# A change to a kernel

A Trainium2 kernel in Tile. Each change is traced through the code before it is run; then its result is given, and at the end why.

## The inputs

From the reference program:

~~~python
D_MODEL = 1024
BATCH = 1
SEQ = 512
DEPTH = 2
DEC_BATCH = 1
DEC_SEQ = 256
PAST_LEN = 128
N_META = 16
D_MIX = D_MODEL
A_WIDTH = 3 * D_MIX // 8
A_HEADS = 6
A_BLOCK = A_WIDTH // A_HEADS
CONV_WIDTH = 4
CONV_LEFT = 2
RG_C = 8.0
B_WIDTH = 3 * D_MIX // 8
B_HEADS = 6
B_HEAD_DIM = B_WIDTH // B_HEADS
HGRN_CHUNK = 64
C_WIDTH = D_MIX - A_WIDTH - B_WIDTH
C_GROUP = 16
C_GROUPS = C_WIDTH // C_GROUP
C_STATE = 64
D_FF = 4 * D_MODEL
EPS = 1e-6
IN_WIDTHS = (A_WIDTH, A_WIDTH, B_WIDTH, B_WIDTH, B_WIDTH, B_WIDTH, B_WIDTH, C_WIDTH)
D_IN = 2 * A_WIDTH + 5 * B_WIDTH + C_WIDTH
kernel_name = "hybrid_bidir_rglru_hgrn2_s5_encoder"
~~~

The reference program's inputs, by name, type and shape:

~~~text
x_prompt: float32 [1, 512, 1024]
x_sample: float32 [1, 256, 1024]
meta_tokens: float32 [16, 1024]
norm_mix: float32 [2, 1024]
w_in: float32 [2, 1024, 2944]
conv_w: float32 [2, 4, 384]
conv_b: float32 [2, 384]
rg_wr: float32 [2, 2, 6, 64, 64]
rg_br: float32 [2, 2, 384]
rg_wi: float32 [2, 2, 6, 64, 64]
rg_bi: float32 [2, 2, 384]
rg_lambda: float32 [2, 2, 384]
hgrn_lb_logits: float32 [2, 2, 384]
s5_a_re: float32 [2, 2, 16, 64]
s5_a_im: float32 [2, 2, 16, 64]
s5_log_dt: float32 [2, 2, 16]
s5_b_re: float32 [2, 2, 16, 64, 16]
s5_b_im: float32 [2, 2, 16, 64, 16]
s5_c_re: float32 [2, 2, 16, 16, 64]
s5_c_im: float32 [2, 2, 16, 16, 64]
s5_d: float32 [2, 256]
s5_glu_w: float32 [2, 256, 256]
s5_glu_b: float32 [2, 256]
mix_gain: float32 [2, 1024]
w_out: float32 [2, 1024, 1024]
norm_mlp: float32 [2, 1024]
w_up: float32 [2, 1024, 4096]
w_down: float32 [2, 4096, 1024]
norm_final: float32 [1024]
~~~

## The kernel

This version passes the check below. Parts that the changes do not touch are left out, as marked.

~~~python
import math
from contextlib import ExitStack, contextmanager
import numpy as np
import concourse.bass as bass
import concourse.tile as tile
from concourse import mybir
F32 = mybir.dt.float32
F32R = mybir.dt.float32r
BF16 = mybir.dt.bfloat16
I32 = mybir.dt.int32
AF = mybir.ActivationFunctionType
ALU = mybir.AluOpType
MULT, ADD, SUB = ALU.mult, ALU.add, ALU.subtract
D = 1024
KD = 8
META = 16
L = 2
DFF = 4096
DIN = 2944
EPS = 1e-6
NTB = 66
XA, GA, XQ, XI, XFF, XFB, XG, XU = 0, 384, 768, 1152, 1536, 1920, 2304, 2688
TWO_PI = 2 * math.pi
MAGIC = 12582912.0
C1 = 6.28125
C2 = float(np.float32(TWO_PI - C1))
C3 = float(TWO_PI - C1 - np.float64(np.float32(TWO_PI - C1)))
GELU_C = 0.044715
ORDER = "hi0 hc0 ri0 rc0 gh0 hf0 hi1 hc1 ri1 rc1 gh1 hf1 hi2 hc2 ri2 rc2 gh2 hf2 si0 sc0 si1 sc1 sf fA fB fC"
def ap(t, off, dims):
    a = t[:] if not isinstance(t, bass.AP) else t
    return bass.AP(a.tensor, a.offset + off, [list(a.ap[0])] + [list(d) for d in dims])
def flat(a):
    names = " ".join("abcdefg"[: len(a.shape) - 1])
    return a.rearrange(f"p {names} -> p ({names})") if len(a.shape) > 2 else a
class Shared:
    def __init__(self, ctx, tc, ins, outs):
        self.tc, self.nc = tc, tc.nc
        self.ins, self.outs = ins, outs
        pool = lambda n, **k: ctx.enter_context(tc.tile_pool(name=n, bufs=1, **k))
        self.cp = pool("c")
        self.dp = pool("dr", space=bass.MemoryType.DRAM)
        self.pp = pool("ps", space=bass.MemoryType.PSUM)
        self.banks = dict(mm=3, hb=3, rb=2)
        self.n = 0
        self.pc = {}
class Stream:
    def __init__(self, ctx, g, name, side, x, y, nx):
        self.g, self.name, self.side = g, name, side
        self.xin, self.yout, self.nx = x, y, nx
        self.T = META + 128 * nx
        self.NC, self.NCH = 2 * nx, self.T // 8
        self.CH = [META + 64 * k for k in range(self.NC)]
        self.halves = tuple((c, min(256 + META * (c == 0), self.T - c), c) for c in range(0, self.T, 256 + META)[: nx // 2]) if nx > 2 else ((0, self.T, 0),)
        self.halves_last = tuple((META + c, 256, c) for c in range(0, self.T - META, 256))
        self.wp = ctx.enter_context(self.tc.tile_pool(name=name + "_w", bufs=1))
        self.op = ctx.enter_context(self.tc.tile_pool(name=name + "_o", bufs=1))
        self.ready = {}
    def __getattr__(self, k):
        return getattr(self.g, k)
    @contextmanager
    def phase(self, name, tags, tmp, bank):
        with ExitStack() as st:
            self.gp = {t: st.enter_context(self.tc.tile_pool(name=f"{self.name}{name}_{t}", bufs=1, side=self.side, reuse_waits="tile")) for t in tags}
            self.tags, self.tmp, self.bank = tags, tmp, bank
            yield
    def _t(self, pool, shape, dt, tag, bufs):
        self.g.n += 1
        return pool.tile(list(shape), dt, tag=tag, name=f"{tag}_{self.g.n}", bufs=bufs)
    def c(self, shape, tag, dt=F32):
        return self._t(self.cp, shape, dt, tag, 1)
    def t(self, tag, shape=None, dt=F32):
        tag = tag or self.tmp
        shape = shape or (128, self.T)
        assert math.prod(shape[1:]) <= self.tags[tag][0], (tag, shape)
        return self._t(self.gp[tag], shape, dt, tag, self.tags[tag][1])
    def s(self, shape=None, dt=F32):
        return self.t(None, shape, dt)
    @contextmanager
    def using(self, tmp, bank):
        was = self.tmp, self.bank
        self.tmp, self.bank = tmp, bank
        yield
        self.tmp, self.bank = was
    def ps(self, tag=None):
        tag = tag or self.bank
        return self._t(self.pp, (128, 512), F32, tag, self.banks[tag])
    def dram(self, shape, tag):
        return self._t(self.dp, shape, F32, tag, 1)
    def buffers(self):
        self.pbd = self.c((128, self.NC, 2, 64), self.name + "pbd")
        self.nc.gpsimd.memset(flat(self.pbd[:]), 0.0)
        self.hdr = [self.dram((128, self.T), f"{self.name}h{k}") for k in range(KD)]
        self.ydr = [self.dram((128, self.T), f"{self.name}y{k}") for k in range(KD)]
    def setup(self):
        nc, g = self.nc, self.g
        ident = g.ident = self.c((128, 128), "ident")
        nc.vector.memset(ident[:], 1.0)
        nc.gpsimd.affine_select(out=ident[:], in_=ident[:], pattern=[[-1, 128]], compare_op=ALU.is_equal, fill=0.0, base=0, channel_multiplier=1)
        g.ones = self.c((128, 1), "ones")
        nc.vector.memset(self.ones[:], 1.0)
        g.bones = self.c((128, 128), "bones")
        nc.vector.memset(self.bones[:], 0.0)
        for h in range(2):
            nc.vector.memset(self.bones[h * 64 : h * 64 + 64, h * 64 : h * 64 + 64], 1.0)
        g.zb = self.c((1, 2), "zb", BF16)
        nc.vector.memset(self.zb[:], 0.0)
        g.consts = {}
        for n, v in (("eps", EPS), ("eps4", 4 * EPS), ("eps16", 16 * EPS), ("halfpi", math.pi / 2)):
            self.consts[n] = t = self.c((128, 1), "k_" + n)
            nc.vector.memset(t[:], v)
        a, b = self.s((128, 64), I32), self.s((128, 64), I32)
        nc.gpsimd.iota(a[:], pattern=[[0, 64]], base=0, channel_multiplier=1)
        nc.gpsimd.iota(b[:], pattern=[[1, 64]], base=0, channel_multiplier=0)
        nc.vector.tensor_scalar(out=a[:], in0=a[:], scalar1=63, scalar2=None, op0=ALU.bitwise_and)
        nc.vector.tensor_tensor(out=a[:], in0=a[:], in1=b[:], op=ALU.bitwise_xor)
        g.masks = {}
        for m in (1, 2, 4, 8, 16, 32):
            mk = self.c((128, 64), f"mk{m}", I32)
            nc.vector.tensor_scalar(out=b[:], in0=a[:], scalar1=2 * m - 0.5, scalar2=None, op0=ALU.is_lt)
            nc.vector.tensor_scalar(out=mk[:], in0=a[:], scalar1=m - 0.5, scalar2=None, op0=ALU.is_gt)
            nc.vector.tensor_tensor(out=mk[:], in0=mk[:], in1=b[:], op=MULT)
            self.masks[m] = mk
        g.eye2 = self.c((32, 16), "eye2")
        nc.vector.tensor_tensor(out=self.eye2[:], in0=ident[0:32, 0:16], in1=ident[0:32, 16:32], op=ADD)
        g.sdr = [
            dict(E=self.dram((4, 2, 128, 2, 2, 128), f"E{l}"), F=self.dram((4, 2, 128, 2, 2, 128), f"F{l}"), W=self.dram((8, 32, 240), f"W{l}"), TB=self.dram((8, 128, 2, 2, NTB), f"TB{l}"), r8=self.c((128, 16), f"r8{l}"))
            for l in range(L)
        ]
    def params(self):
        nc, g, ident = self.nc, self.g, self.ident
        I = self.ins
# ... lines 133 to 142 left out
        ps = self.ps()
# ... lines 144 to 151 left out
        ps = self.ps()
# ... lines 153 to 192 left out
        for n in ("rg_br", "rg_bi", "s5_glu_b"):
            a = self.pc[n]
            self.half[n] = t = self.c((128, a.shape[1]), "h_" + n)
            nc.vector.tensor_scalar(out=t[:], in0=a, scalar1=0.5, scalar2=None, op0=MULT)
    def gate_weights(self, l, i):
        gw = self.t("gw", (128, 2, 2, 128))
        self.nc.gpsimd.memset(flat(gw[:]), 0.0)
        for g, n in ((0, "rg_wr"), (1, "rg_wi")):
            for par in range(2):
                r = slice(par * 64, par * 64 + 64)
                self.nc.sync.dma_start(gw[r, :, g, r], self.ins[n][l, :, 2 * i + par].rearrange("d k j -> k d j"))
        return gw
    def columns(self, n, group, q=None):
        nc = self.nc
# ... lines 207 to 209 left out
        for name, pat in group:
            a = self.ins[name]
            a = a.rearrange("l d (gp g2) p -> (l d gp) (g2 p)", g2=2) if pat is None else a.rearrange(pat, p=128)
            (q or nc.sync).dma_start(r[off : off + a.shape[0], :], a)
            where[name] = (off, a.shape[0])
            off += a.shape[0]
        ps = self.ps()
        nc.tensor.transpose(ps[:, 0:off], r[0:off, :], self.ident[0:off, 0:off])
# ... lines 218 to 221 left out
    def load(self, first):
# ... lines 223 to 234 left out
        h = [self.t("h") for _ in range(KD)]
        self.x = [(self._t(self.op, (128, T), F32R, f"xh{k}", 1), self._t(self.op, (128, T), F32R, f"xl{k}", 1)) for k in range(KD)]
        stat = [self.ps("hb") for _ in self.halves]
        sq = self.c((128, 8), self.name + "sq")
        for b, (c0, w, _) in enumerate(self.halves):
# ... lines 240 to 248 left out
            for k in range(KD):
                ps = self.ps("mm")
# ... lines 251 to 255 left out
                gk = gain[:, k : k + 1]
                hi, lo = self.x[k]
                nc.scalar.activation(hi[:, sl], ps[:, 0:w], AF.Copy, scale=gk)
                nc.vector.scalar_tensor_tensor(out=lo[:, sl], in0=ps[:, 0:w], scalar=gk, in1=hi[:, sl].bitcast(F32), op0=MULT, op1=SUB)
                (nc.vector.tensor_copy, nc.scalar.copy)[k % 2](h[k][:, sl], ps[:, 0:w])
        if first:
            first.params()
        self.r1 = self._t(self.op, (128, T), F32, "r1", 1)
        self.rstd([(x[:, 0:w], c0, w) for x, (c0, w, _) in zip(stat, self.halves)], 1.0 / D, "eps", out=self.r1)
        for k in range(KD):
            nc.sync.dma_start(self.hdr[k][:], h[k][:])
    def final(self, m, t):
# ... lines 268 to 271 left out
                nc.sync.dma_start(self.gain[b][:], self.ins["norm_final"][b * 512 : b * 512 + 512].rearrange("(a f) -> a f", a=1).to_broadcast([128, 512]))
            self.done, self.early, self.sq = [], [], None
        self.done.append(t)
        was, self.sq = self.sq, self.s((128, n))
        nc.scalar.activation(self.sq[:], t[:], AF.Square)
        if 0 < m < KD - 1:
            nc.gpsimd.tensor_tensor(out=self.sq[:], in0=self.sq[:], in1=was[:], op=ADD)
        def turn(i, b):
            ps = self.ps("hb")
            for k in range(4):
                nc.tensor.transpose(ps[:, k * 128 : k * 128 + 128], self.done[4 * b + k][:, i * 128 : i * 128 + 128], self.ident[:])
            return ps
        def put(i, b, o):
            (nc.sync, nc.scalar)[b].dma_start(self.yout[0, i * 128 : i * 128 + 128, b * 512 : b * 512 + 512], o[:])
        if m == 3:
            for i in range(nt):
                o = self.t("t", (128, 512))
                nc.vector.tensor_tensor(out=o[:], in0=turn(i, 0)[:], in1=self.gain[0][:], op=MULT)
                self.early.append(o)
        if m == KD - 1:
            ps = self.ps("rb")
            for i in range(nt):
                for j, q in enumerate((was, self.sq)):
                    nc.tensor.matmul(ps[:, i : i + 1], q[:, i * 128 : i * 128 + 128], self.ones[:, 0:1], start=(j == 0), stop=(j == 1))
            st = self.t("t", (128, nt))
            nc.vector.tensor_scalar(out=st[:], in0=ps[:, 0:nt], scalar1=1.0 / D, scalar2=EPS, op0=MULT, op1=ADD)
            nc.vector.reciprocal(st[:], st[:])
            nc.scalar.activation(st[:], st[:], AF.Sqrt)
            for i in range(nt):
                r = st[:, i : i + 1]
                o = self.early[i]
                nc.scalar.activation(o[:], o[:], AF.Copy, scale=r)
                put(i, 0, o)
                o = self.t("t", (128, 512))
                nc.vector.scalar_tensor_tensor(out=o[:], in0=turn(i, 1)[:], scalar=r, in1=self.gain[1][:], op0=MULT, op1=MULT)
                put(i, 1, o)
    def split(self, k, y, gain, rs=None, n=None):
        nc, n = self.nc, n or self.T
        hi = self._t(self.op, (128, n), F32R, f"xh{k}", 1)
        lo = self._t(self.op, (128, n), F32R, f"xl{k}", 1)
        if rs is None:
            nc.scalar.activation(hi[:], y[:], AF.Copy, scale=gain)
            nc.vector.scalar_tensor_tensor(out=lo[:], in0=y[:], scalar=gain, in1=hi[:].bitcast(F32), op0=MULT, op1=SUB)
        else:
            nc.vector.scalar_tensor_tensor(out=y[:], in0=y[:], scalar=gain, in1=rs[:], op0=MULT, op1=MULT)
            nc.scalar.activation(hi[:], y[:], AF.Copy)
            nc.gpsimd.tensor_tensor(out=lo[:], in0=y[:], in1=hi[:].bitcast(F32), op=SUB)
        return hi, lo
    def sumsq(self, ys):
        nc = self.nc
        acc = None
        for y in ys:
            q = self.s()
            nc.scalar.activation(q[:], y[:], AF.Square)
            if acc is not None:
                nc.gpsimd.tensor_tensor(out=q[:], in0=q[:], in1=acc[:], op=ADD)
            acc = q
        return self.total(acc, self.halves)
    def total(self, acc, parts, w=None):
        out = []
        for c0, n, _ in parts:
            ps = self.ps()
            self.nc.tensor.matmul(ps[:, 0:n], ap(self.ones, 0, [[0, 128]]) if w is None else w[:], acc[:, c0 : c0 + n], start=True, stop=True)
            out.append((ps[:, 0:n], c0, n))
        return out
    def rstd(self, pss, scale, eps, out=None):
        r = out or self.s()
        for ps, c0, n in pss:
            self.nc.scalar.activation(r[:, c0 : c0 + n], ps, AF.Ln, scale=scale, bias=self.consts[eps][:])
        self.nc.scalar.activation(r[:], r[:], AF.Exp, scale=-0.5)
        return r
    def wsplit(self, raw):
        hi = self._t(self.wp, raw.shape, F32R, "wh", 2)
        lo = self._t(self.wp, raw.shape, F32R, "wl", 2)
        self.nc.scalar.activation(hi[:], raw, AF.Copy)
        self.nc.gpsimd.tensor_tensor(out=lo[:], in0=raw, in1=hi[:].bitcast(F32), op=SUB)
        return hi, lo
    def raw(self, shape):
        return self._t(self.wp, shape, F32, "wr", 3)
    def product(self, w, xs, halves, evac):
        nc = self.nc
        for b, (c0, n, o) in enumerate(halves):
            ps = self.ps("mm")
            last = len(xs) - 1
            for k, (xh, xl) in enumerate(xs):
                wh, wl = w[k]
                nc.tensor.matmul(ps[:, 0:n], wh, xh[:, c0 : c0 + n], start=(k == 0), stop=False)
                nc.tensor.matmul(ps[:, 0:n], wh, xl[:, c0 : c0 + n], start=False, stop=False)
                nc.tensor.matmul(ps[:, 0:n], wl, xh[:, c0 : c0 + n], start=False, stop=(k == last))
            evac(b, ps[:, 0:n])
    def fetch(self, name, l, c):
        key = name, l, c
        if key not in self.ready:
            raw = self.raw((128, KD, 128))
            self.nc.sync.dma_start(raw[:], self.ins[name][l].rearrange("(k p) f -> p k f", p=128)[:, :, c : c + 128])
            hi, lo = self.wsplit(raw[:])
            self.ready[key] = [(hi[:, k], lo[:, k]) for k in range(KD)]
        return self.ready[key]
    def project(self, l, cols, evacs):
        for c, ev in zip(cols, evacs):
            self.product(self.fetch("w_in", l, c), self.x, self.halves, ev)
    def scaled(self, out):
        def ev(b, ps):
            c0, n, _ = self.halves[b]
            sl = slice(c0, c0 + n)
            self.nc.vector.tensor_tensor(out=out[:, sl], in0=ps, in1=self.r1[:, sl], op=MULT)
        return ev
    def gelu(self, x):
        nc = self.nc
        u = self.s()
        nc.scalar.activation(u[:], x[:], AF.Square)
        nc.vector.scalar_tensor_tensor(out=u[:], in0=u[:], scalar=1.0 / GELU_C, in1=x[:], op0=ADD, op1=MULT)
        nc.scalar.activation(u[:], u[:], AF.Tanh, scale=math.sqrt(2.0 / math.pi) * GELU_C)
        nc.vector.scalar_tensor_tensor(out=x[:], in0=u[:], scalar=1.0, in1=x[:], op0=ADD, op1=MULT)
    def rglru_in(self, l, i):
        nc, T = self.nc, self.T
        xp = self.s((128, T + 3))
        for c0, n in ((0, 2), (T + 2, 1)):
            nc.gpsimd.memset(xp[:, c0 : c0 + n], 0.0)
        gw = self.gate_weights(l, i)
        def ev(b, ps):
            c0, n, _ = self.halves[b]
            nc.vector.tensor_tensor(out=xp[:, c0 + 2 : c0 + 2 + n], in0=ps, in1=self.r1[:, c0 : c0 + n], op=MULT)
        g = self.s()
        self.project(l, (XA + 128 * i, GA + 128 * i), (ev, self.scaled(g)))
        return xp, g, gw
    def rglru(self, l, i, xp, g, gw):
        nc, W = self.nc, self.T
        cw = lambda j: self.pc["conv_w"][:, (l * 4 + j) * 3 + i : (l * 4 + j) * 3 + i + 1]
        xc = self.s()
        nc.scalar.activation(xc[:], xp[:, 0:W], AF.Identity, scale=cw(0), bias=self.pc["conv_b"][:, l * 3 + i : l * 3 + i + 1])
        for j in range(1, 4):
            nc.vector.scalar_tensor_tensor(out=xc[:], in0=xp[:, j : j + W], scalar=cw(j), in1=xc[:], op0=MULT, op1=ADD)
        ts, aq = [], []
        for d in range(2):
            c = (l * 2 + d) * 3 + i
            col = lambda t: t[:, c : c + 1]
            t = [self.s((128, W)) for _ in range(2)]
            for gi, b in ((0, "rg_br"), (1, "rg_bi")):
                for c0, n, _ in self.halves:
                    ps = self.ps()
                    nc.tensor.matmul(ps[:, 0:n], gw[:, d, gi], xc[:, c0 : c0 + n], start=True, stop=True)
                    nc.scalar.activation(t[gi][:, c0 : c0 + n], ps[:, 0:n], AF.Tanh, scale=0.5, bias=col(self.half[b]))
            a, q = self.s((128, W)), self.s((128, W))
            nc.scalar.activation(a[:], t[0][:], AF.Exp, scale=col(self.sn4), bias=col(self.sn4))
            nc.scalar.activation(t[0][:], t[0][:], AF.Tanh, scale=col(self.sp4), bias=col(self.sp4))
            before = nc.scalar.activation(q[:], a[:], AF.Square)
            nc.vector.scalar_tensor_tensor(out=q[:], in0=q[:], scalar=1.0, in1=t[0][:], op0=ADD, op1=MULT)
            nc.vector.scalar_tensor_tensor(out=t[1][:], in0=t[1][:], scalar=1.0, in1=xc[:], op0=ADD, op1=MULT)
            ts.append(t)
            aq.append((a, q))
        self.gelu(g)
        hs = []
        for d in range(2):
            (a, q), t = aq[d], ts[d]
# ... lines 427 to 432 left out
            else:
                rev = lambda x: ap(x, W - 1, [[-1, W]])
                nc.vector.tensor_tensor_scan(out=rev(hh), data0=rev(a), data1=rev(q), initial=0.0, op0=MULT, op1=ADD)
            hs.append(hh)
        nc.gpsimd.tensor_tensor(out=hs[0][:], in0=hs[0][:], in1=hs[1][:], op=ADD)
        nc.vector.tensor_tensor(out=g[:], in0=g[:], in1=hs[0][:], op=MULT)
        return g
    def hgrn_in(self, l, i):
        nc, T = self.nc, self.T
        FP, K2, Q, V = self.t("hd", (128, 2, T)), self.t("hd", (128, 2, T)), self.s(), self.s()
        self.project(l, (XFF + 128 * i, XFB + 128 * i), [self.scaled(K2[:, d]) for d in range(2)])
        for d in range(2):
# ... lines 445 to 454 left out
    def to_tokens(self, src, dst, dstm):
        nc, w = self.nc, 128 * self.nx
        ps = self.ps()
        for k in range(self.nx):
            nc.tensor.transpose(ps[:, k * 128 : k * 128 + 128], src[:, META + 128 * k : META + 128 * k + 128], self.ident[:])
        pm, o = (ps, w) if w < 512 else (None, 0)
        if dstm is not None:
            pm = pm or self.ps()
            nc.tensor.transpose(pm[0:META, o : o + 128], src[:, 0:META], self.ident[:])
        nc.scalar.activation(flat(dst[:]), ps[:, 0:w], AF.Copy)
        if dstm is not None:
            nc.scalar.activation(dstm[:], pm[0:META, o : o + 128], AF.Copy)
# ... lines 467 to 484 left out
    def hgrn(self, l, FP, K2, Q, V):
        nc, tt, T, n = self.nc, self.nc.vector.tensor_tensor, self.T, self.NC
        VT, VTm = self.s((128, self.nx, 128)), self.t("hm", (META, 128))
        self.to_tokens(V, VT, VTm)
        K = self.s()
        tt(out=K[:], in0=K2[:, 0], in1=K2[:, 1], op=ADD)
        P, Pm = self.s((128, 128 * self.nx)), self.t("hn", (META, 2 * META))
        self.scores(K, Q, P, Pm, 0)
        QF = self.t("hd", (128, 2, T))
        tt(out=QF[:], in0=FP[:], in1=ap(Q, 0, [[0, 2], [1, T]]), op=MULT)
        for m in (1, 2, 4, 8, 16, 32):
# ... lines 496 to 505 left out
            self.scores(Km, Qm, P, Pm, m)
        tot = self.t("hn", (128, 2, n))
        nc.vector.tensor_copy(tot[:], ap(FP, META + 63, [[T, 2], [64, n]]))
        KT, KTm = [self.s((128, self.nx, 128)) for _ in range(2)], self.t("hm", (META, 128))
        for d in range(2):
            self.to_tokens(K2[:, d], KT[d], KTm if d == 0 else None)
        SB = self.t("hd", (128, 2, n, 64))
        for d in range(2):
            pss = [self.ps(), self.ps()]
            col = {}
            for k in range(n):
# ... lines 517 to 522 left out
                for h in range(2):
                    hs = slice(h * 64, h * 64 + 64)
                    nc.tensor.matmul(pss[par][hs, at : at + 64], kt[:, hs], vt[:, hs], start=True, stop=True)
            prev = None
            for k in range(n) if d == 0 else range(n - 1, -1, -1):
# ... lines 528 to 539 left out
        O = self.s()
        zero = lambda ps, w: nc.tensor.matmul(ps[:, 0:w], ap(self.zb, 0, [[0, 128]]), ap(self.zb, 0, [[0, w]]), start=True, stop=False, skip_group_check=True)
        mm = lambda out, w, x: nc.tensor.matmul(out, w, x, start=False, stop=False, skip_group_check=True)
        ps, mo = self.ps(), 64 * n
# ... lines 544 to 564 left out
        nc.scalar.activation(q[:], O[:], AF.Square)
        rs = self.rstd(self.total(q, self.halves, self.bones), 1.0 / 64, "eps")
        tt(out=O[:], in0=O[:], in1=rs[:], op=MULT)
        return O
    def hgrn_gate(self, l, i):
        nc = self.nc
        g, t = self.s(), self.s()
        self.project(l, [XG + 128 * i], [self.scaled(g)])
        nc.scalar.activation(t[:], g[:], AF.Tanh, scale=0.5)
        nc.vector.scalar_tensor_tensor(out=g[:], in0=t[:], scalar=1.0, in1=g[:], op0=ADD, op1=MULT)
        return g
    def s5_setup(self, l):
        nc, I, dr = self.nc, self.ins, self.sdr[l]
# ... lines 578 to 580 left out
        are, aim, dt = self.pc["s5_a_re"][:, ls], self.pc["s5_a_im"][:, ls], self.dt[:, ls]
        BRI = self.s((128, 2, 16, 16))
# ... lines 583 to 586 left out
        def sm(w):
            if pools[1] + w > 576:
                pools[:] = [self.s((128, 576)), 0]
            pools[1] += w
            return pools[0][:, pools[1] - w : pools[1]]
        def cmul(o, a, b, t, tt=tt):
            tt(out=t[0], in0=a[1], in1=b[1], op=MULT)
            tt(out=t[1], in0=a[0], in1=b[1], op=MULT)
            tt(out=o[1], in0=a[1], in1=b[0], op=MULT)
            tt(out=o[0], in0=a[0], in1=b[0], op=MULT)
            tt(out=o[0], in0=o[0], in1=t[0], op=SUB)
            tt(out=o[1], in0=o[1], in1=t[1], op=ADD)
# ... lines 599 to 614 left out
        PW = self.s((128, 2, 16, 9))
# ... lines 616 to 621 left out
        for _ in range(3):
# ... lines 623 to 640 left out
        ar1, be, den, t1 = sm(16), [sm(16), sm(16)], sm(16), sm(16)
# ... lines 642 to 673 left out
        CL = self.s((128, 4, 2, 64))
# ... lines 675 to 680 left out
        BD = [self.s((128, 2, 8, 32)) for _ in range(2)]
# ... lines 682 to 687 left out
        CT = self.s((128, 4, 128))
        ps = self.ps()
# ... lines 690 to 692 left out
        for qd in range(4):
            pt = self.ps()
            for d in range(2):
                g0 = 8 * d + 2 * qd
                pwr = lambda ri, n0, st, n: ap(PW, ri * 144 + g0 * 9 + n0, [[9, 2], [st, n], [0, 16]])
                EN, tE = self.s((128, 2, 2, 8, 16)), self.s((128, 2, 2, 8, 16))
                p = [pwr(i, 7 * d, 1 - 2 * d, 8) for i in range(2)]
                bb = [ap(BB, i * 256 + g0 * 16, [[16, 2], [0, 8], [1, 16]]) for i in range(2)]
                cmul([EN[:, i] for i in range(2)], bb, p, [tE[:, i] for i in range(2)])
                FN, tF = self.s((128, 2, 2, 9, 16)), [self.s((128, 2, 9, 16)) for _ in range(2)]
                p = [pwr(i, 8 * d, 1 - 2 * d, 9) for i in range(2)]
                ct = [ap(CT, (2 * d + i) * 128 + 2 * qd * 16, [[16, 2], [0, 9], [1, 16]]) for i in range(2)]
                cmul([FN[:, :, i] for i in range(2)], ct, p, [x[:] for x in tF], (nc.gpsimd if l == 0 else v).tensor_tensor)
                ps = self.ps()
                for g in range(2):
                    for ri in range(2):
                        nc.tensor.transpose(ps[:, (g * 2 + ri) * 128 : (g * 2 + ri) * 128 + 128], flat(EN[:, ri, g]), self.ident[:])
                ET = self.s((128, 2, 2, 128))
                for ri, sg in ((0, 1.0), (1, -1.0)):
                    nc.scalar.activation(ET[:, :, ri], ps[:].rearrange("p (g r f) -> p g r f", g=2, r=2)[:, :, ri], AF.Copy, scale=sg)
                nc.sync.dma_start(dr["E"][qd, d].rearrange("p g r f -> p (g r f)"), flat(ET[:]))
                nc.sync.dma_start(dr["F"][qd, d].rearrange("p g r f -> p (g r) f"), FN[:].rearrange("p g r a b -> p (g r) (a b)")[:, :, (1 - d) * 16 : (9 - d) * 16])
                for g in range(2):
                    for ri in range(2):
                        nc.tensor.matmul(pt[0:32, (g * 2 + d) * 128 : (g * 2 + d) * 128 + 128], BD[d][:, ri, 2 * qd + g], flat(FN[:, g, ri, d : d + 8]), start=(ri == 0), stop=(ri == 1))
            pv = pt[0:32].rearrange("p (g d m h) -> p g d m h", g=2, d=2, m=8)
            W, dg = self.s((32, 2, 15, 16)), self.s((32, 2, 16))
            nc.scalar.activation(W[:, :, 7:15], pv[:, :, 0], AF.Copy)
            nc.scalar.activation(W[:, :, 0:7], pv[:, :, 1, 0:7], AF.Copy)
            tt(out=W[:, :, 7], in0=W[:, :, 7], in1=pv[:, :, 1, 7], op=ADD)
            dc = self.dcol[:, l * 8 + 2 * qd : l * 8 + 2 * qd + 2]
            tt(out=dg[:], in0=self.eye2[:].unsqueeze(1).to_broadcast([32, 2, 16]), in1=dc.unsqueeze(2).to_broadcast([32, 2, 16]), op=MULT)
            tt(out=W[:, :, 7], in0=W[:, :, 7], in1=dg[:], op=ADD)
            nc.sync.dma_start(dr["W"][2 * qd : 2 * qd + 2].rearrange("g p x -> p g x"), W[:].rearrange("p g a b -> p g (a b)"))
    def s5_in(self, l, ft):
        x = self.s()
        self.project(l, [XU + 128 * ft], [self.scaled(x)])
        return x
    def s5(self, l, ft, XUt):
        nc, dr, N = self.nc, self.sdr[l], self.NCH
        tt = nc.vector.tensor_tensor
        ng = min(4, self.tags[self.tmp][0] // 128)
        X = [self.s((N, ng, 8, 16)) for _ in range(8 // ng)]
        for b in range(2):
            ps = self.ps()
            for j in range(4):
                nc.tensor.transpose(ps[0:N, j * 128 : j * 128 + 128], ap(XUt, 7 - b * 4 - j, [[8, N]]), self.ident[:])
            for q, x in enumerate(X):
                nc.scalar.activation(x[:, :, b * 4 : b * 4 + 4], ps[0:N].rearrange("p (j g h) -> p g j h", j=4, g=8)[:, ng * q : ng * q + ng], AF.Copy)
        ZT = [self.s((N, ng, 8, 16)) for _ in range(8 // ng)]
        for gq in range(4):
            gp = ft * 4 + gq
            UT, TB = self.s((128, 256)), self.s((128, 2, 2, NTB))
            TT = UT[:].rearrange("p (g f) -> p g f", g=2)
            U = self.t("su", (128, 2, N))
            if ng == 4:
                E, F = (self.s((128, 2, 2, 128)) for _ in range(2))
                e, f = ([x[:, d] for d in range(2)] for x in (E, F))
                nc.sync.dma_start(flat(E[:]).rearrange("p (d x) -> p d x", d=2), dr["E"][gp // 2, :, :, gp % 2].rearrange("d p r f -> p d (r f)"))
            else:
                e, f = ([self.s((128, 2, 128)) for _ in range(2)] for _ in range(2))
                for d in range(2):
                    nc.sync.dma_start(flat(e[d][:]), dr["E"][gp // 2, d, :, gp % 2].rearrange("p r f -> p (r f)"))
            ps = self.ps()
            for g2 in range(2):
                g = gq * 2 + g2
                nc.tensor.transpose(ps[:, g2 * N : g2 * N + N], flat(X[g // ng][:, g % ng]), self.ident[0:N, 0:N])
            nc.scalar.activation(flat(U[:]), ps[:, 0 : 2 * N], AF.Copy)
            nc.sync.dma_start(flat(TB[:]), flat(dr["TB"][gp]))
            if ng == 4:
                nc.sync.dma_start(flat(F[:]).rearrange("p (d x) -> p d x", d=2), dr["F"][gp // 2, :, :, gp % 2].rearrange("d p r f -> p d (r f)"))
            else:
                for d in range(2):
                    nc.sync.dma_start(flat(f[d][:]), dr["F"][gp // 2, d, :, gp % 2].rearrange("p r f -> p (r f)"))
            w = dr["W"][gp]
            for g2 in range(2):
                nc.sync.dma_start(TT[:, g2], bass.AP(w.tensor, w.offset + g2 * 16 * 240, [[16, 8], [240, 16], [1, 128]]))
            AB = [self.s((128, 2, 2, N)) for _ in range(2)]
            ps = self.ps()
            for d in range(2):
                for ri in range(2):
                    for g2 in range(2):
                        nc.tensor.matmul(ps[g2 * 64 : g2 * 64 + 64, (d * 2 + ri) * N : (d * 2 + ri) * N + N], e[d][:, ri, g2 * 64 : g2 * 64 + 64], U[:, g2], start=True, stop=True)
            o = lambda t, o, s1: ap(t, o, [[2 * N, 2], [s1, 2], [1, N]])
            tb = lambda i: ap(TB, i * 2 * NTB, [[NTB, 2], [0, 2], [1, N]])
            tt(out=o(AB[0], 0, N), in0=o(ps, 0, N), in1=tb(0), op=MULT)
            tt(out=o(AB[1], 0, N), in0=o(ps, N, -N), in1=tb(1), op=MULT)
            v = lambda t, o: ap(t, o, [[2 * N, 2], [1, N]])
            nc.gpsimd.tensor_tensor(out=v(AB[0], 0), in0=v(AB[0], 0), in1=v(AB[1], 0), op=ADD)
            nc.gpsimd.tensor_tensor(out=v(AB[0], N), in0=v(AB[0], N), in1=v(AB[1], N), op=SUB)
            GH = [self.s((128, 2, 2, N)) for _ in range(2)]
            for d in range(2):
                for ri in range(2):
                    x = (d * 2 + ri) * N
                    sc = lambda t: ap(t, x, [[1, N]]) if d == 0 else ap(t, x + N - 1, [[-1, N]])
                    nc.vector.tensor_tensor_scan(out=sc(GH[0]), data0=ap(dr["r8"], 8 * d + gp, [[0, N]]), data1=sc(AB[0]), initial=0.0, op0=MULT, op1=ADD)
            tt(out=o(AB[0], 0, N), in0=o(GH[0], 0, N), in1=tb(0), op=MULT)
            tt(out=o(AB[1], 0, N), in0=o(GH[0], N, -N), in1=tb(1), op=MULT)
            for d in range(2):
                for ri, op in ((0, SUB), (1, ADD)):
                    x = (d * 2 + ri) * N
                    sh = lambda t: ap(t, x + d, [[1, N - 1]])
                    nc.gpsimd.tensor_tensor(out=ap(GH[1], x + 1 - d, [[1, N - 1]]), in0=sh(AB[0]), in1=sh(AB[1]), op=op)
                nc.gpsimd.memset(ap(GH[1], d * 2 * N + (0, N - 1)[d], [[N, 2]]), 0.0)
            for g2 in range(2):
                ps = self.ps()
                r = slice(g2 * 64, g2 * 64 + 64)
                out = ps[0:N, 0:128]
                nc.tensor.matmul(out, U[:, g2], TT[:, g2], start=True, stop=False)
                for d in range(2):
                    for ri in range(2):
                        nc.tensor.matmul(out, GH[1][r, d, ri], f[d][r, ri], start=False, stop=(d == 1 and ri == 1))
                for b, zt in enumerate(ZT):
                    nc.scalar.activation(zt[:, :, gq * 2 + g2], ps[0:N, b * ng * 16 : b * ng * 16 + ng * 16].rearrange("p (j h) -> p j h", j=ng), AF.Copy)
        z = self.s()
        for b in range(2):
            ps = self.ps()
            for j in range(4):
                i = 4 * b + j
                nc.tensor.transpose(ps[:, j * N : j * N + N], flat(ZT[i // ng][:, i % ng]), self.ident[0:N, 0:N])
            nc.scalar.activation(ap(z, b * 4, [[1, 4], [8, N]]), ps[:, 0 : 4 * N].rearrange("p (j c) -> p j c", j=4), AF.Copy)
        self.gelu(z)
        return z
    def s5_glu(self, l, Z):
        nc = self.nc
        gw = [self.s((128, 256)) for _ in range(2)]
        for k in range(2):
            nc.sync.dma_start(gw[k][:], self.ins["s5_glu_w"][l, k * 128 : k * 128 + 128])
        ys = []
        for m in range(2):
            t = self.s()
            for c0, n, _ in self.halves:
                ps = self.ps()
                for k in range(2):
                    nc.tensor.matmul(ps[:, 0:n], gw[k][:, m * 128 : m * 128 + 128], Z[k][:, c0 : c0 + n], start=(k == 0), stop=(k == 1))
                nc.scalar.activation(t[:, c0 : c0 + n], ps[:, 0:n], AF.Tanh, scale=0.25, bias=self.half["s5_glu_b"][:, l * 2 + m : l * 2 + m + 1])
            ys.append(t)
        for t, z in zip(ys, Z):
            nc.vector.scalar_tensor_tensor(out=t[:], in0=t[:], scalar=1.0, in1=z[:], op0=ADD, op1=MULT)
        return ys
    def norm_in(self, l, h):
        gain = self.pc["norm_mix"]
        self.x = [self.split(k, h[k], gain[:, l * KD + k : l * KD + k + 1]) for k in range(KD)]
        self.fetch("w_in", l, XFF)
        pss = self.sumsq(h)
        self.r1 = self._t(self.op, (128, self.T), F32, "r1", 1)
        self.rstd(pss, 1.0 / D, "eps", out=self.r1)
        for k in range(KD):
            self.nc.sync.dma_start(self.hdr[k][:], h[k][:])
    def mix(self, l):
        nc = self.nc
        got = {}
        def finish(k0, nk):
            ys = []
            for k in range(k0, k0 + nk):
                ys.append(self.s())
                nc.sync.dma_start(ys[-1][:], self.ydr[k][:])
            r = self.rstd(self.sumsq(ys), 1.0 / (128 * nk), "eps4" if k0 == 3 else "eps16")
            for k, y in enumerate(ys, k0):
                self.x[k] = self.split(k, y, self.pc["mix_gain"][:, l * KD + k : l * KD + k + 1], r)
        keep = lambda k, y: nc.sync.dma_start(self.ydr[k][:], y[:])
        def step(op, i):
            if op == "hi":
                got["h", i] = self.hgrn_in(l, i)
            elif op == "hc":
# ... lines 858 to 875 left out
        for w in ORDER.split():
            tag = "hs" if w[0] == "h" or w in ("gh0", "gh1", "gh2", "fB") else "ss" if w[0] == "s" and "ss" in self.tags else "rs"
            with self.using(tag, "hb" if tag == "hs" else "rb"):
                if w[0] == "f":
                    finish(*dict(fA=(0, 3), fB=(3, 3), fC=(6, 2))[w])
                else:
                    step(w[:2], int(w[2:] or 0))
    def mix_out(self, l):
# ... lines 884 to 887 left out
        for m in range(KD):
            raw = self.raw((128, KD, 128))
            nc.sync.dma_start(raw[:], src[:, :, m * 128 : m * 128 + 128])
            hi, lo = self.wsplit(raw[:])
            t, res = self.t("h", (128, n)), self.s((128, n))
            nc.sync.dma_start(res[:], self.hdr[m][:, self.T - n : self.T])
            def ev(b, ps, t=t, res=res):
                c0, w, o = halves[b]
                nc.vector.tensor_tensor(out=t[:, o : o + w], in0=ps, in1=res[:, o : o + w], op=ADD)
            self.product([(hi[:, k], lo[:, k]) for k in range(KD)], self.x, halves, ev)
            new.append(t)
        return new
    def mlp(self, l, h):
        nc = self.nc
        n = h[0].shape[1]
        halves = self.halves if n == self.T else tuple((o, w, o) for _, w, o in self.halves_last)
        self.x = [self.split(k, h[k], self.pc["norm_mlp"][:, l * KD + k : l * KD + k + 1], n=n) for k in range(KD)]
        self.fetch("w_up", l, 0)
        down = self.ins["w_down"][l]
        NB = 8
        def ups(b):
            us = []
            for mp in range(2):
                for mi in range(2):
                    c0 = b * 512 + mp * 256 + mi * 128
                    w = self.fetch("w_up", l, c0)
                    t = self.s((128, n))
                    def ev(bb, ps, t=t):
                        sl = slice(halves[bb][0], halves[bb][0] + halves[bb][1])
                        nc.scalar.activation(t[:, sl], ps, AF.Relu)
                        nc.vector.tensor_tensor(out=t[:, sl], in0=t[:, sl], in1=ps, op=MULT)
                    self.product(w, self.x, halves, ev)
                    u = self.t("u", (128, 2, n), F32R)
                    nc.scalar.activation(u[:, 0], t[:], AF.Copy)
                    nc.gpsimd.tensor_tensor(out=u[:, 1], in0=t[:], in1=u[:, 0].bitcast(F32), op=SUB)
                    us.append((u[:, 0], u[:, 1]))
            return us
        def downs(b, us):
            for mq in range(2):
                for mp in range(2):
                    raw = self.raw((128, 4, 256))
                    c0 = mq * 512 + mp * 256
                    nc.sync.dma_start(raw[:], down[b * 512 : b * 512 + 512, c0 : c0 + 256].rearrange("(k p) f -> p k f", p=128))
                    hi, lo = self.wsplit(raw[:])
                    for mi in range(2):
                        m = mq * 4 + mp * 2 + mi
                        ms_ = slice(mi * 128, mi * 128 + 128)
                        def ev(bb, ps, t=h[m]):
                            sl = slice(halves[bb][0], halves[bb][0] + halves[bb][1])
                            nc.vector.tensor_tensor(out=t[:, sl], in0=ps, in1=t[:, sl], op=ADD)
                        self.product([(hi[:, k, ms_], lo[:, k, ms_]) for k in range(4)], us, halves, ev)
                        if b == NB - 1:
                            nc.vector.tensor_tensor(out=h[m][:], in0=h[m][:], in1=r2[:], op=MULT)
                            if l == L - 1:
                                self.final(m, h[m])
        us = ups(0)
        acc = self.s((128, n))
        nc.vector.tensor_tensor(out=acc[:], in0=h[0][:], in1=h[0][:], op=MULT)
        for t in h[1:]:
            q = self.s((128, n))
            nc.vector.tensor_tensor(out=q[:], in0=t[:], in1=t[:], op=MULT)
            nc.vector.tensor_tensor(out=acc[:], in0=acc[:], in1=q[:], op=ADD)
        pss = self.total(acc, halves)
        ms, r2 = self.s((128, n)), self._t(self.op, (128, n), F32, "r1", 1)
        for ps, c0, w in pss:
            nc.vector.tensor_scalar(out=ms[:, c0 : c0 + w], in0=ps, scalar1=1.0 / D, scalar2=EPS, op0=MULT, op1=ADD)
        for t in h:
            nc.vector.tensor_tensor(out=t[:], in0=t[:], in1=ms[:], op=MULT)
        nc.vector.reciprocal(r2[:], ms[:])
        for b in range(NB):
            nxt = ups(b + 1) if b + 1 < NB else None
            downs(b, us)
            us = nxt
        return h
    def mixers(self, l, **k):
        U = self.T + 3
        with self.phase(f"m{l}", {t: (dict(gw=512, hm=128, hn=32, su=2 * self.NCH, hd=2 * self.T).get(t, U), n) for t, n in k.items()}, "rs", "rb"):
            self.mix(l)
    def feed(self, l, **k):
        with self.phase(f"f{l}", {t: (dict(u=2 * self.T, t=512).get(t, self.T), n) for t, n in k.items()}, "m", "rb"):
            h = self.mlp(l, self.mix_out(l))
            if l + 1 < L:
                self.norm_in(l + 1, h)
MIX_A = dict(gw=2, hm=3, hn=4, su=2, hd=5, hs=9, rs=13)
MIX_B = dict(gw=2, hm=3, hn=4, su=2, hd=5, hs=9, rs=12, ss=18)
def trunk_kernel(tc, ins, outs):
    with ExitStack() as ctx:
        g = Shared(ctx, tc, ins, outs)
        a = Stream(ctx, g, "a", "left", ins["x_prompt"], outs[0], 4)
        b = Stream(ctx, g, "b", "right", ins["x_sample"], outs[1], 2)
        with a.phase("s0", dict(p=(10752, 1), t=(576, 11)), "t", "rb"):
            a.setup()
            a.buffers()
            b.buffers()
            with b.phase("i", dict(x=(D, 3), m=(D, 2), h=(b.T, 8)), "m", "rb"):
                b.load(a)
            a.s5_setup(0)
        b.mixers(0, **MIX_B)
        with a.phase("i", dict(x=(D, 5), m=(D, 1), h=(a.T, 8)), "m", "rb"):
            a.load(None)
        a.mixers(0, **MIX_A)
        b.feed(0, h=8, m=3, u=6)
        with a.phase("s1", dict(p=(10752, 1), t=(576, 11)), "t", "rb"):
            a.s5_setup(1)
        b.mixers(1, **MIX_B)
        a.feed(0, h=8, m=3, u=6)
        a.mixers(1, **MIX_A)
        b.feed(1, h=8, m=3, u=6, t=6)
        a.feed(1, h=8, m=3, u=6, t=9)
_INS = [
    "x_prompt", "x_sample", "meta_tokens", "norm_mix", "w_in", "conv_w", "conv_b", "rg_wr", "rg_br", "rg_wi", "rg_bi", "rg_lambda",
    "hgrn_lb_logits", "s5_a_re", "s5_a_im", "s5_log_dt", "s5_b_re", "s5_b_im", "s5_c_re", "s5_c_im", "s5_d", "s5_glu_w", "s5_glu_b",
    "mix_gain", "w_out", "norm_mlp", "w_up", "w_down", "norm_final",
]
_OUTS = [((1, 512, 1024), "float32"), ((1, 256, 1024), "float32")]
def kernel(**inputs):
    import concourse.bacc as _bacc
    import concourse.tile as _tile
    from concourse import mybir as _mybir
    from concourse.bass_utils import run_bass_kernel_spmd as _run
    nc = _bacc.Bacc("TRN2", target_bir_lowering=False, num_devices=1)
    arrays, ins, outs = {}, {}, []
    for name in _INS:
        a = np.ascontiguousarray(inputs[name])
        arrays[f"in_{name}_dram"] = a
        ins[name] = nc.dram_tensor(f"in_{name}_dram", a.shape, _mybir.dt.from_np(a.dtype), kind="ExternalInput").ap()
    for i, (shape, dtype) in enumerate(_OUTS):
        outs.append(nc.dram_tensor(f"out_{i}_dram", shape, _mybir.dt.from_np(np.dtype(dtype)), kind="ExternalOutput").ap())
    with _tile.TileContext(nc, schedule_with_timeline_sim=True) as tc:
        trunk_kernel(tc, ins, outs)
    r = _run(nc, [arrays], core_ids=[0])
    return tuple(r.results[0][f"out_{i}_dram"] for i in range(len(_OUTS)))
~~~

## The check

Each version is built for the chip and then run in the instruction-level simulator with its race detector on. The run must end, and the outputs must be finite and agree with the reference within bounds. A version can fail by a data race, a semaphore race, a deadlock, NaN or inf, wrong values, a read of memory that it has not written, or a refusal by the build. The simulator fills memory that was never written with NaN and refuses most reads of bytes that still belong to an earlier tile. Tile gives a tile its slot at its first write; tiles of one tag take their slots in the order in which the code first writes them, while other ready work may be reordered; a deadlock over slots is found when the kernel is built.

## Change 1, to the kernel above

~~~diff
--- before.py
+++ after.py
@@ -39,6 +39,7 @@
         self.ins, self.outs = ins, outs
         pool = lambda n, **k: ctx.enter_context(tc.tile_pool(name=n, bufs=1, **k))
         self.cp = pool("c")
+        self.wp = pool("w")
         self.dp = pool("dr", space=bass.MemoryType.DRAM)
         self.pp = pool("ps", space=bass.MemoryType.PSUM)
         self.banks = dict(mm=3, hb=3, rb=2)
@@ -53,7 +54,6 @@
         self.CH = [META + 64 * k for k in range(self.NC)]
         self.halves = tuple((c, min(256 + META * (c == 0), self.T - c), c) for c in range(0, self.T, 256 + META)[: nx // 2]) if nx > 2 else ((0, self.T, 0),)
         self.halves_last = tuple((META + c, 256, c) for c in range(0, self.T - META, 256))
-        self.wp = ctx.enter_context(self.tc.tile_pool(name=name + "_w", bufs=1))
         self.op = ctx.enter_context(self.tc.tile_pool(name=name + "_o", bufs=1))
         self.ready = {}
     def __getattr__(self, k):
@@ -341,13 +341,13 @@
         self.nc.scalar.activation(r[:], r[:], AF.Exp, scale=-0.5)
         return r
     def wsplit(self, raw):
-        hi = self._t(self.wp, raw.shape, F32R, "wh", 2)
-        lo = self._t(self.wp, raw.shape, F32R, "wl", 2)
+        hi = self._t(self.wp, raw.shape, F32R, "wh", 3)
+        lo = self._t(self.wp, raw.shape, F32R, "wl", 3)
         self.nc.scalar.activation(hi[:], raw, AF.Copy)
         self.nc.gpsimd.tensor_tensor(out=lo[:], in0=raw, in1=hi[:].bitcast(F32), op=SUB)
         return hi, lo
     def raw(self, shape):
-        return self._t(self.wp, shape, F32, "wr", 3)
+        return self._t(self.wp, shape, F32, "wr", 4)
     def product(self, w, xs, halves, evac):
         nc = self.nc
         for b, (c0, n, o) in enumerate(halves):
@@ -969,7 +969,7 @@
             if l + 1 < L:
                 self.norm_in(l + 1, h)
 MIX_A = dict(gw=2, hm=3, hn=4, su=2, hd=5, hs=9, rs=13)
-MIX_B = dict(gw=2, hm=3, hn=4, su=2, hd=5, hs=9, rs=12, ss=18)
+MIX_B = dict(gw=2, hm=3, hn=4, su=2, hd=5, hs=9, rs=12, ss=12)
 def trunk_kernel(tc, ins, outs):
     with ExitStack() as ctx:
         g = Shared(ctx, tc, ins, outs)
~~~

### Trace

1. The hunks in order.
   - Hunk 1: `self.wp = pool("w")` in `Shared`, one SBUF pool.
   - Hunk 2: drops the pool that each `Stream` had.
   - Hunk 3: tags `wh` and `wl` go from 2 to 3 slots, `wr` from 3 to 4.
   - Hunk 4: `MIX_B` tag `ss` goes from 18 to 12 slots, for both `b.mixers` calls.

2. Does `self.wp` resolve? `Stream` no longer sets it, so `__getattr__` returns `getattr(self.g, k)`. The object `g` is built before either stream. Closed.

3. Space. Each weight tile is 1024 fp32 elements per partition, 4 KiB. Before: (3+2+2)·4 = 28 KiB per stream, 56 in all. After: (4+3+3)·4 = 40 KiB. `ss` also gives back 6·1088 B. The total falls. Closed.

4. Can the shared weight pool overtake a prefetched tile? `ready` stays per stream. `b.norm_in(1, h)` fetches `w_in` XFF at the end of `b.feed(0)`. `a.s5_setup(1)` follows, whose printed lines call no `wsplit`, and then `b.mixers(1)`. `a.feed(0)` ends with its own prefetch, directly before `a.mixers(1)`. In `mlp`, `self.fetch("w_up", l, 0)` is consumed by `ups(0)`. No other stream's `wsplit` falls between in the printed code. Prefetches inside `load` or `step` are in lines left out, and nothing rests on them.

5. `ss` sizes. `using(tag, ...)` picks `ss` for steps starting with "s" when the tag exists, with bank tag `rb` (2 banks). For b, T = 272, U = 275, N = 34, and `ng = min(4, 275 // 128)` = 2. Hence `X` is 4 tiles and `ZT` is 4 tiles. Since `g // ng` equals gq, X[gq] has its last read in trip gq. `U` is in `su`.

6. First-write order in one gq: e0, e1, TB, f0, f1, UT, AB0, AB1, GH0, GH1; in trip 0 the four ZT tiles follow, as every `zt` is written there.

7. Step sc0, gq=0. After the transposes X1..X3 remain. At GH0: 3 + TB + f0, f1 + UT + AB0, AB1 + GH0 = 10. At ZT: 3 + f0, f1 + UT + GH1 + 4 = 11. It fits.

8. Step sc0, gq=1. Held: ZT 4, X2, X3, then e0, e1, TB, f0, f1 = 11, and UT makes 12. The e matmuls need only e and U, so e is released. Then AB0 and AB1 bring the count to 4+2+1+2+1+2 = 12, and GH0 is the 13th. Is this stuck? AB1's write ends the reads of the e-product `ps`. Then both `rb` banks can take the two output tiles, whose first matmuls `nc.tensor.matmul(out, U[:, g2], TT[:, g2], start=True, stop=False)` need no GH. Running both early releases UT, which admits GH0. So this trip can survive by reordering; the count alone does not close it as a deadlock.

9. Step sc1. `z = self.s()` in sc0 is also an `ss` tile. `s5_glu(self, l, Z)` reads Z[0] and Z[1] together, and again in `in1=z[:]`. `step` is left out, but the order "si0 sc0 si1 sc1 sf" puts the glu after sc1, so Z0 stays held. XU1 is done after the X transposes.
   - gq=0 at ZT: Z0 1 + X 3 + f 2 + UT + GH1 + ZT 4 = 12. Exactly full, and it fits.
   - gq=1: Z0, ZT 4, X2, X3, TB, f0, f1, UT = 11 once e is released. AB0 makes 12. AB1 is the 13th.

10. Can any of the 12 be released before AB1 is written?
   - TB is read by the AB1 write itself (`in1=tb(1)`).
   - f0, f1 wait for GH1, which needs AB1.
   - AB0 is read with AB1 in the gpsimd add.
   - ZT tiles are written again in later trips.
   - X2, X3 feed transposes of trips 2 and 3, whose `rb` tiles come after this trip's output tiles in first-write order.
   - UT needs both output `ps` tiles begun. One `rb` bank still holds the e-product, which `in0=o(ps, N, -N)` for AB1 must read. Only one other bank is free, so the escape of step 8 is gone.
   - Z0 waits for the glu, after z of sc1.
   
   AB1 waits for a slot, and every holder waits directly or indirectly on AB1. This is a cycle.

11. With 18 slots the same place peaks at 14 or so, so the old value agrees with the count. Stream a uses `rs` of 13 with U = 531, ng = 4, hence 2 X and 2 ZT tiles; it is untouched.

12. Weighing. The pool merge closes on printed lines. The `ss` cut leaves 12 slots for 13 tiles at sc1, gq=1 of `b.mixers(0)`, and no allowed reordering of the printed code releases one. A slot deadlock is found at build, ahead of any numeric effect. The forecast is a deadlock; the residual doubt is the unprinted handling of z in `step`.

Verdict before the run: it deadlocks (chance of passing: 6 in 100).

### Result

The version deadlocked.

~~~text
DeadlockException: Deadlock detected!
Tile m_1340_7153 (needed by I-7154, InstDMACopy from kernel.py::893) is waiting for a slot of tag 'm' of pool 'bf0_m' (bufs=3); all of that tag's slots are held by m_1322_7048, m_1328_7083, m_1334_7118.
Tile gw_1096_5988 (needed by I-5989, InstMemset from kernel.py::199) is waiting for a slot of tag 'gw' of pool 'am0_gw' (bufs=2); all of that tag's slots are held by gw_864_4288, gw_980_5138.
Tile ss_647_3167 (needed by I-3178, InstTensorTensor from kernel.py::779) is waiting for a slot of tag 'ss' of pool 'bm0_ss' (bufs=12); all of that tag's slots are held by ss_604_3004, ss_615_3057, ss_616_3058, ss_619_3077, ss_620_3078, ss_621_3079, ss_622_3080, ss_638_3148, ss_639_3149, ss_643_3153, ss_644_3154, ss_646_3166.
Tile rb_652_3205 (needed by I-3206, InstMatmult from kernel.py::801) is waiting for a slot of tag 'rb' of pool 'ps' (bufs=2); all of that tag's slots are held by rb_648_3168, rb_651_3195.
Tile wh_911_4600 (needed by I-4602, InstActivation from kernel.py::346) is waiting for a slot of tag 'wh' of pool 'w' (bufs=3); all of that tag's slots are held by wh_872_4355, wh_897_4476, wh_906_4542.
Tile wr_987_5203 (needed by I-5204, InstDMACopy from kernel.py::366) is waiting for a slot of tag 'wr' of pool 'w' (bufs=4); all of that tag's slots are held by wr_910_4598, wr_916_4663, wr_921_4721, wr_982_5145.
Tile mm_875_4385 (needed by I-4386, InstMatmult from kernel.py::358) is waiting for a slot of tag 'mm' of pool 'ps' (bufs=3); all of that tag's slots are held by mm_869_4301, mm_870_4327, mm_874_4359.
If the tiles on a line above must be live at the same time, raise bufs= for their tag or give some of them another tag.
  line 1016, in kernel: with _tile.TileContext(nc, schedule_with_timeline_sim=True) as tc:
~~~

## Trying a fix

Steps 9 and 10 found this: AB1 is `ss_647`, the 13th tile for `bufs=12`. `ss_604` is Z0, `ss_646` AB0; `rb_648` and `rb_651` fill `rb`, blocking `rb_652`. The change's `ss=12` is at fault. GH0 follows, so trip gq=1 needs 14 slots; shared `wp` can stay.

~~~diff
--- before.py
+++ after.py
@@ -970,5 +970,5 @@
                 self.norm_in(l + 1, h)
 MIX_A = dict(gw=2, hm=3, hn=4, su=2, hd=5, hs=9, rs=13)
-MIX_B = dict(gw=2, hm=3, hn=4, su=2, hd=5, hs=9, rs=12, ss=12)
+MIX_B = dict(gw=2, hm=3, hn=4, su=2, hd=5, hs=9, rs=12, ss=14)
 def trunk_kernel(tc, ins, outs):
     with ExitStack() as ctx:
~~~

In sc1, gq=1 the peak is Z0, ZT 4, X2, X3, TB, f0, f1, UT, AB0, AB1, GH0: 14. Trip 0 peaks at 12, and later trips hold fewer X tiles. Program order therefore fits, in both `b.mixers` calls. Space stays below the first kernel's, with 16 KiB less for weights and four fewer `ss` tiles. The risk is a fault of the merged weight pool that this deadlock hid, or an unprinted use of `ss`; both look small. Chance of passing: 88 in 100.

The patched version passed the check.

The run confirms that 14 `ss` slots end the deadlock with the merged weight pool kept; the patched version was not run on a chip. It cures the shortage by supplying two more slots, and adds no order. It gives up two of the six slots the change took from `ss`. Both `b.mixers` calls read `MIX_B`, so the one line mends both. The try's sentence that trip gq=1 needs 14 slots is too strict: 14 is the peak when every first write runs in program order. With 13 slots AB1 would fit, its write would end the reads of the e-product, and the early release of UT from step 8 could then admit GH0. A run with 13 is not shown.

## Why change 1 failed

The rule that decides the case comes from the check's text: a tile takes its slot at its first write, and tiles of one tag are first written in code order. A tag therefore needs as many slots as tiles are live together at the fullest first write, unless other ready work can release one early. Before the change, `ss=18` stood above the peak of 14 and protected these lines. The message's other lines are likely knock-on waits.

On a chip. The build stops while the instructions are being ordered, so no program exists and nothing reaches a chip.

The trace in hindsight. Steps 9 and 10 decided it, and they hold. Step 8's survival in the first half is borne out, since the stop comes in the second half. Step 9 inferred from `ORDER`, with `step` left out, that z of the first half stays live; `ss_604` among the holders settles it. Step 11's "14 or so" recounts to exactly 14. Step 4 left prefetches in unprinted lines open; the patched version keeps the shared weight pool with the same slot counts and passes, so that merge is not the cause.

To carry over. When a change cuts the slots of one tag, count the live tiles at each first write in the later call too, with results kept from the earlier call, and check whether the PSUM tag's slots still allow the early release that the count relies on.
